# A change to a kernel

A Trainium2 kernel in raw Bass. Each change is traced through the code before it is run; then its result is given, and at the end why.

## The inputs

From the reference program:

~~~python
D_MODEL = 1024
BATCH = 1
SEQ = 256
DEPTH = 2
N_MIXERS = 2
N_HEADS = 16
HEAD_DIM = D_MODEL // N_HEADS
MOBA_BLOCK = 256
MOBA_TOPK = 3
Q_CHUNK = 32
ROPE_THETA = 10000.0
CONV_WIDTH = 3
D_FF = 2816
RMS_EPS = 1e-6
NEG_INF = -1e30
N_CONV_LAYERS = (DEPTH + 1) // 2
N_ATTN_LAYERS = DEPTH // 2
DEPTH_2 = 1
HEAD_DIM_2 = 64
Q_BLOCK = 128
EPS = 1e-6
NEG = -1e30
FORCE_SCORE = 1e4
SB_HEADS = 8
SB_W = SB_HEADS * HEAD_DIM_2
NSA_HEADS = 8
NSA_GROUPS = 2
NSA_HPG = NSA_HEADS // NSA_GROUPS
NSA_W = NSA_HEADS * HEAD_DIM_2
NSA_KV_W = NSA_GROUPS * HEAD_DIM_2
CMP_LEN = 32
CMP_STRIDE = 16
SEL_BLOCK = 64
SEL_TOPN = 4
WINDOW = 256
HGRN_HEADS = 4
HGRN_DK = 128
HGRN_DV = 128
HGRN_K_W = HGRN_HEADS * HGRN_DK
HGRN_V_W = HGRN_HEADS * HGRN_DV
HGRN_CHUNK = 64
N_BRANCH = 3
IN_SPLITS = (SB_W, SB_W, SB_W, NSA_W, 6 * NSA_KV_W, 3 * NSA_HEADS, HGRN_K_W, HGRN_K_W, HGRN_V_W, HGRN_V_W, N_BRANCH * D_MODEL)
IN_WIDTH = sum(IN_SPLITS)
PEER_HEADS = 8
PEER_NKEYS = 128
PEER_TOPK = 16
def setup_inputs(seed=0):
    out = dict(first_inputs(seed))
    for name, value in second_inputs(seed + 1).items():
        if name != "x":
            out[name + "_2"] = value
    return out
def setup_inputs(seed=0):
    import zlib
    import numpy as np
    out = dict(_drawn_inputs(seed))
    spreads = {}
    factors = {'ffn_norm': 3.174,
     'norm_mix_2': 6.92,
     'norm_ffn_2': 64.0,
     'nsa_cmp_pe_2': 31.928,
     'hgrn_norm_2': 24.224,
     'norm_final_2': 8.1}
    for name, (base, spread) in spreads.items():
        noise = np.random.default_rng([zlib.crc32(name.encode()), seed]).standard_normal(out[name].shape)
        drawn = base * np.exp(spread * noise) if base else spread * noise
        out[name] = jnp.asarray(drawn.astype(out[name].dtype))
    for name, factor in factors.items():
        out[name] = (out[name] * factor).astype(out[name].dtype)
    return out
~~~

## The kernel

This version passes the check below. Parts that the changes do not touch are left out, as marked.

~~~python
import numpy as np
import concourse.bass as bass
from concourse import mybir
F32 = mybir.dt.float32
F32R = mybir.dt.float32r
F16 = mybir.dt.float16
U32 = mybir.dt.uint32
ALU = mybir.AluOpType
ACT = mybir.ActivationFunctionType
AX = mybir.AxisListType
P = 128
T = 256
D = 1024
KD = D // P
FF = 2816
NF = FF // P
HD = 64
EPS = 1e-6
NEG = -1e30
SCALE = HD ** -0.5
RING = 3
LEVELS = [1 << l for l in range(8)]
NKEY = 128
TOPK = 16
PH = 8
CMP = 16
SC3 = 384
# ... lines 28 to 44 left out
class Step:
    def __init__(self, s, stride=0, i=None):
        self.s, self.stride, self.i = s, stride, i
    def lin(self, a, b=0):
        v = a * self.s + b
        return v if self.i is None else self.i * (a * self.stride) + v
    def mod(self, n, a=1, b=0):
        assert self.i is None or (a * self.stride) % n == 0
        return (a * self.s + b) % n
class Chain:
    def __init__(self, eng, sem):
        self.eng, self.sem, self.n, self.per, self.i = eng, sem, 0, 0, None
# ... lines 57 to 66 left out
def steps(eng, chain, lo, hi, body, fn, first=0, per=0):
    n = lo
    while n < min(first, hi):
        fn(Step(n))
        n += 1
    turns = (hi - n) // body
    if turns > 1:
        with eng.Fori(0, turns) as i:
            if chain is not None:
                at = chain.n
                chain.i, chain.per = i, per * body
            for u in range(body):
                fn(Step(n + u, body, i))
            if chain is not None:
                assert chain.n - at == per * body, (chain.n - at, per, body)
                chain.n = at + per * body * turns
                chain.i = None
        n += body * turns
    while n < hi:
        fn(Step(n))
        n += 1
def chunk_plan():
    at, out = 0, {}
# ... lines 90 to 96 left out
CH = chunk_plan()
UP0, DOWN0 = CH["peer"], CH["peer"] + NKEY
HALF = NKEY // 2
# ... lines 100 to 105 left out
def build(nc, stream, xT, par, con, alibi_t, wg, wcmpk, wcmpv, peT, subk, fin2, y):
    def sem(name):
        return nc.alloc_semaphore(name)
    def sb(name, shape, dt=F32):
        return nc.alloc_sbuf_tensor(name, shape, dt)
    base = (nc.sbuf_base + 63) // 64 * 64
# ... lines 112 to 129 left out
        def take(self, *dims, parts=P, dt=F32):
            o = self.at
            size = int(np.prod(dims)) // (2 if dt == F16 else 1)
            self.at += (size + 7) // 8 * 8
            assert self.at <= self.end, (self.at, self.end)
            return at(o, *dims, parts=parts, dt=dt)
    l_ = Area(0)
    raw = l_.take(RING, D)
    w_hi, w_lo = l_.take(RING, D, dt=F32R), l_.take(RING, D, dt=F32R)
    x = l_.take(KD, T)
    O_HH = l_.at
# ... lines 141 to 143 left out
    ones, eps, g_both, r_tok = l_.take(T), l_.take(1), l_.take(KD), l_.take(2)
    O_NORM = l_.at
# ... lines 146 to 149 left out
    def con_(name, n=None):
        o = COFF[name]
        return cons[:, o:o + (n or dict(CPARTS)[name])]
# ... lines 153 to 155 left out
    ps = nc.alloc_psum_tensor("ps", [P, 8, 512], F32)
    acc = ps[:, 0:4, :]
# ... lines 158 to 173 left out
    O_OT = m_.at
# ... lines 175 to 189 left out
    wk_s, wv_s = c_.take(16, HD), c_.take(16, HD)
    pe_s = c_.take(32, parts=HD)
# ... lines 192 to 194 left out
    st_s, st_l = at(O_OT, 8, SC3), at(O_OT + 8 * SC3, 8, SC3)
    assert O_OT + 16 * SC3 <= O_HF
    s_ = Area(SCR)
    alibi = s_.take(8, SC3)
# ... lines 199 to 205 left out
    h_o = g_.take(4, T)
# ... lines 207 to 213 left out
    emap = at(A0, NKEY, T)
    assert A0 + T * NKEY <= END
    t_ = Area(A0 + HALF * T, A0 + NKEY * T)
    O_TQ = t_.at
    t_q, t_s = t_.take(PH, T), t_.take(32, NKEY)
    t_1 = at(O_TQ, P // 2, TOPK, 2, dt=F16)
    t_b, t_if = t_.take(32, TOPK), t_.take(32, TOPK, 2, dt=F16)
    t_i = t_.take(32, TOPK).bitcast(U32)
    t_c = t_.take(16, TOPK * TOPK)
    t_g = t_.take(16, TOPK)
    t_w, t_wi, t_wj = (t_.take(16, TOPK).bitcast(U32) for _ in range(3))
# ... lines 225 to 231 stand in the diff
    gate_part = b_.take(2, T, dt=F16)
    iota_b = b_.take(P, 2, dt=F16)
    hot_b, hot_a = b_.take(GT // 2, P, 2, dt=F16), b_.take(2, GT // 2, HALF, 2, dt=F16)
    ez = [(z_hi, z_lo), (at(O_NORM, T, dt=F32R), at(O_NORM + T, T, dt=F32R))]
    y_out = at(O_HH, 2, D)
    fin_row = at(O_HH + 2 * D, D)
    y_sum, y_mean, y_r = (at(O_HH + 3 * D + 8 * i, 2) for i in range(3))
    s_x = sem("x_loaded")
    s_gain = sem("first_weights_loaded")
    s_par = sem("params_loaded")
    s_con = sem("constants_loaded")
# ... lines 243 to 249 stand in the diff
    s_ones = sem("ones_written")
    x_part = sem("x_part_updated")
    sq_part = sem("square_ready")
# ... lines 253 to 271 left out
    z_ready = sem("z_ready")
# ... lines 273 to 276 left out
    s_read = sem("scores_read")
# ... lines 278 to 290 left out
    hg_dve_s, hg_pe_s, hg_act_s = sem("hgrn_vector_stage"), sem("hgrn_tensor_stage"), sem("hgrn_scalar_stage")
# ... lines 292 to 296 left out
    tk_pe, tk_act, tk_dve = sem("topk_tensor_stage"), sem("topk_scalar_stage"), sem("topk_vector_stage")
# ... lines 298 to 300 left out
    tok_done, tok_sum, tok_scaled = sem("token_half_summed"), sem("token_square_sum"), sem("token_mean_square")
    tok_mean, tok_rms, y_normed = sem("token_mean_recip"), sem("token_rms_recip"), sem("y_part_normed")
    s_fin = sem("final_weight_loaded")
    NCH = CH["end"]
    ZB = {"sc": 0, "ffn0": KD, "ffn1": KD + NF, "merge": KD + 2 * NF, "peer": 2 * KD + 2 * NF}
# ... lines 306 to 320 left out
        steps(sp, None, 1, NCH, RING, one, first=4 * RING)
    def split_hi(act, st, a, b):
# ... lines 323 to 327 left out
        nc.scalar.activation(w_hi[:, r, :], raw[:, r, :], ACT.Copy).then_inc(hi_done, 1)
# ... lines 329 to 338 left out
    def walk_act(act, st, a, b):
        act.wait_ge(chunk_done, st.lin(a, b + 1))
# ... lines 341 to 347 left out
    def arrived(pe, st, a, b):
        r = st.mod(RING, a, b)
        pe.wait_ge(lo_done[r], lo_count(st, a, b))
        return r
    def exact(out, lhs, rhs, start, stop, **kw):
        nc.tensor.matmul(out, lhs[0], rhs[0], start=start, stop=False, **kw)
        nc.tensor.matmul(out, lhs[0], rhs[1], start=False, stop=False, **kw)
        return nc.tensor.matmul(out, lhs[1], rhs[0], start=False, stop=stop, **kw)
    def transposed(out, v, unit):
        return nc.tensor.transpose(out, v, unit)
    def wt(r, k):
        return w_hi[:, r, k * P:k * P + P], w_lo[:, r, k * P:k * P + P]
    def up(pe, slot, out, k0=0, nk=KD, rhs=(h_hi, h_lo), r0=0, inc=True, hwait=None):
        for k in range(nk):
            if hwait is not None and k % 2 == 0:
                pe.wait_ge(h_part, hwait + k // 2 + 1)
            ins = exact(out, wt(slot, k0 + k), (rhs[0][:, r0 + k, :], rhs[1][:, r0 + k, :]), k == 0, k == nk - 1)
        if inc:
            ins.then_inc(chunk_done, 1)
    def down(pe, slot, src, first, final):
        for o in range(KD):
            ins = exact(acc[:, o // 2, (o % 2) * T:(o % 2) * T + T], wt(slot, o), src, first and o % 2 == 0,
                        final, skip_group_check=True)
            if final and o % 2 and o < KD - 1:
                ins.then_inc(pair_done, 1)
        ins.then_inc(chunk_done, 1)
    def up_at(name, per, j, u):
# ... lines 375 to 413 stand in the diff
                nc.vector.scalar_tensor_tensor(y_out[:, c, f], acc_tok[:, c, f], y_r[:, c:c + 1], fin_row[:, f],
                                               ALU.mult, ALU.mult).then_inc(y_normed, 1)
    def keep_clock_pe(n, b, cols=T):
        for _ in range(n):
            nc.tensor.matmul(ps[:, b, 0:cols], ones[:, 0:P], ones[:, 0:cols], start=True, stop=True)
    def sums_pe(pe, i, k):
        pe.wait_ge(sq_part, 4 * i + k + 1)
        for j in (2 * k, 2 * k + 1):
            ins = nc.tensor.matmul(ps[:, 7, 0:T], ones[:, 0:P], sq[:, j, :], start=(j == 0), stop=(j == 7))
        if k == 3:
            ins.then_inc(sum_ready, 1)
    def first_pe(pe, i, slot, out, beside=True):
        hi_, lo_ = wide[i]
        for k in range(4):
# ... lines 428 to 430 left out
            for j in (2 * k, 2 * k + 1):
                ins = exact(out, wt(slot, j), (hi_[:, j, :], lo_[:, j, :]), j == 0, j == KD - 1)
        ins.then_inc(chunk_done, 1)
    def folded_pe(v, b):
        for j in range(2):
            ins = nc.tensor.matmul(ps[:, b, 0:T], ones[:, 0:P], v[:, j, :], start=j == 0, stop=j == 1)
        ins.then_inc(sum_ready, 1)
    def r_tok_pe(pe, n, row=rstd):
        pe.wait_ge(r_ready, n)
        for c in range(2):
            ins = nc.tensor.matmul(ps[:, 3, c:c + 1], row[:, c * P:c * P + P], ident[:, 0:1], start=c == 0, stop=c == 1,
                                   skip_group_check=True)
# ... lines 443 to 447 left out
    def gated_pe(pe, name, n, ups, body, free, free_base, i):
        def one(st):
            if st.s < n:
                if st.s >= 2:
                    pe.wait_ge(free, st.lin(1, free_base - 1))
                for u in range(ups):
                    slot = arrived(pe, st, *up_at(name, ups + 1, st.s, u))
# ... lines 455 to 463 left out
            if st.s >= 2:
                pe.wait_ge(z_ready, st.lin(1, ZB[name] - 1))
                r = arrived(pe, st, *down_at(name, ups + 1, n, st.s))
                down(pe, r, gz[st.mod(2)], st.s == 2, st.s == n + 1)
        steps(pe, None, 0, n, body, one, first=3)
# ... lines 469 to 482 left out
    def root_act(act, n):
        act.wait_ge(sum_ready, n + 1)
        nc.scalar.activation(norm_t[:, :], ps[:, 7, 0:T], ACT.Sqrt, bias=eps[:, 0:1], scale=1.0 / D).then_inc(rms_ready, 1)
# ... lines 486 to 546 left out
        both = cons[:, o:o + 2 * T].rearrange("p (a t) -> p a t", a=2)
# ... lines 548 to 550 left out
    def residual_add_dve(dve, stage, last, k):
        if k < 3:
            dve.wait_ge(pair_done, 3 * stage + k + 1)
        else:
            dve.wait_ge(chunk_done, last)
        nc.vector.tensor_tensor(x[:, 2 * k:2 * k + 2, :], x[:, 2 * k:2 * k + 2, :],
                                acc[:, k, :].rearrange("p (a t) -> p a t", a=2), ALU.add).then_inc(x_part, 1)
# ... lines 558 to 560 left out
    def split_pe(pe):
        g, c = TC["p_split"], CH["p_split"]
        for n in range(16):
# ... lines 564 to 570 left out
            ins.then_inc(chunk_done, 1)
# ... lines 572 to 580 left out
    def split_act(act):
# ... lines 582 to 588 left out
        for n in range(16):
            act.wait_ge(chunk_done, CH["p_split"] + n + 1)
# ... lines 591 to 597 left out
            if n == 8:
                act.wait_ge(square_scaled, 1)
                nc.scalar.activation(norm_t, conv_u, ACT.Sqrt, bias=eps[:, 0:1], scale=1.0 / D).then_inc(rms_ready, 1)
# ... lines 601 to 604 left out
    def split_dve(dve, dc):
        last = CH["p_split"]
        r4, r5, both = rstd, rope_a, rope_b
# ... lines 608 to 663 left out
    def split_z(dve, dc, st, name, per, n, last=False):
        hi_, lo_ = gz[st.mod(2)]
        dve.wait_ge(z_full, st.lin(1, ZB[name] + 1))
        if st.s >= 2:
            a, b = down_at(name, per, n, st.s)
            dve.wait_ge(chunk_done, st.lin(a, b + 1))
        dc.link(nc.vector.tensor_copy(hi_, z_f))
        nc.vector.tensor_tensor(lo_, z_f, hi_.bitcast(F32), ALU.subtract).then_inc(z_ready, 1)
# ... lines 672 to 681 left out
    def ffn_dve(dve, dc, name, wname, sems0):
        n = NF
        def one(st, last=False):
# ... lines 685 to 688 left out
            dve.wait_ge(chunk_done, st.lin(a, b + 1))
            if st.s >= 1:
                dve.wait_ge(z_ready, st.lin(1, ZB[name]))
# ... lines 692 to 721 left out
        steps(act, None, 0, NF, 2, one, first=2)
        walk_act(act, Step(NF), *down_at(name, 3, NF, NF))
    def sc_dve(dve, dc):
        def one(st, last=False):
            par = st.mod(2)
            for u in range(3):
# ... lines 728 to 732 left out
                if u == (2 if st.s == 0 else 1):
                    dve.wait_ge(c_copied, st.lin(1, 1))
                    if st.s >= 1:
                        dve.wait_ge(z_ready, st.lin(1))
                    dc.mark(nc.vector.tensor_tensor(rope_b, silu_o, rope_a, ALU.mult))
                    dc.link(nc.vector.tensor_tensor(copied[:, 0, :], bank(par, 0), rstd[:, :], ALU.mult))
            dve.wait_ge(chunk_done, st.lin(a, b + 1))
# ... lines 740 to 746 left out
    def sc_act(act):
        def one(st):
            for u in range(2):
                walk_act(act, st, *up_at("sc", 4, st.s, u))
            if st.s >= 1:
                act.wait_ge(z_ready, st.lin(1))
            nc.scalar.activation(silu_o, bank(st.mod(2), 1), ACT.Copy).then_inc(c_copied, 1)
# ... lines 754 to 771 left out
    def tokens_pe(pe, name, n, src, skip=0):
        g = TC[name] + skip
        for i in range(n // 2):
            pe.wait_ge(tile_copied, g - 1 + i if i < 2 else g - 2 + 2 * i)
            for u in range(2):
# ... lines 777 to 783 left out
                ins.then_inc(chunk_done, 1)
    def tokens_act(act, name, n, skip=0, scale=lambda c: 1.0):
        for i in range(n // 2):
            for u in range(2):
                act.wait_ge(chunk_done, CH[name] + skip + 2 * i + u + 1)
# ... lines 789 to 793 left out
    def copy_heads(act, n):
        src = bank(n % 2, 0)
# ... lines 796 to 808 left out
    def query_act(act):
        for n in range(KD):
            act.wait_ge(chunk_done, CH["pq"] + n + 1)
            nc.scalar.activation(t_q[:, n, :], bank(n % 2, 0), ACT.Copy).then_inc(tile_copied, 1)
# ... lines 813 to 835 left out
    def qk_pe(pe):
# ... lines 837 to 842 left out
        def one(st):
            if st.s >= 2:
                pe.wait_ge(tile_copied, st.lin(1, -1))
            slot = arrived(pe, st, 1, CH["qkv"])
# ... lines 847 to 854 left out
        steps(pe, None, 0, 16, 6, one, first=4)
        swap(Step(16))
        r_tok_pe(pe, 1)
    def qk_act(act):
        def one(st):
            act.wait_ge(chunk_done, st.lin(1, CH["qkv"] + 1))
            if st.s >= 2:
                act.wait_ge(rope_done, st.lin(1, -1))
            nc.scalar.activation(copied[:, st.mod(2), :], bank(st.mod(2), 0), ACT.Copy).then_inc(tile_copied, 1)
            split_hi(act, st, 1, CH["qkv"] + RING)
        steps(act, None, 0, 16, 6, one, first=4)
# ... lines 866 to 875 left out
        steps(dve, dc, 0, 16, 6, one, first=4, per=2)
    def prev(st, n=1):
        return Step(st.s - n, st.stride, st.i)
    def score_bank(base, j):
        return (4, 5, 2, 3)[j % 4] if base == HB["moba"] else 4 + j % 2
    def head_stages_pe(pe, base, q, k, v):
        tb = TB[base]
        def scores(j):
            read = base + j - (2 if base == HB["moba"] else 0)
            if read > 0:
                pe.wait_ge(s_read, read)
# ... lines 887 to 900 left out
        def values(j):
# ... lines 902 to 907 left out
            nc.tensor.matmul(ps[:, p, HD:2 * HD], a_t[:, p, 2 * P:SC3], v(j, 1), start=False,
# ... lines 909 to 921 left out
    def half_of(j):
        return slice(j % 2 * HD, j % 2 * HD + HD)
    def copy_weights(act, base, st):
        act.wait_ge(et_ready, st.lin(1, TB[base] + 1))
        if base + st.s >= 2:
            act.wait_ge(pv_ready, st.lin(1, base - 1))
        nc.scalar.activation(a_t[:, st.mod(2), :], ps[:, 6 + st.mod(2), 0:SC3], ACT.Copy).then_inc(et_copied, 1)
# ... lines 929 to 934 stand in the diff
                    act.wait_ge(et_ready, st.lin(1, TB[base] - 1))
                for c, (lo, hi) in enumerate(((0, P), (P, SC3))):
                    ins = nc.scalar.activation(a_e[:, p, lo:hi], a_s[:, p, lo:hi], ACT.Exp,
# ... lines 938 to 945 stand in the diff
        one(Step(n))
        one(Step(n + 1))
    def soft_dve(dve, dc, base, n, bias, out, loop=True, beside=None):
        def score(st):
            p = st.mod(2)
# ... lines 951 to 953 left out
            for c, (lo, hi) in enumerate(((0, P), (P, SC3))):
                ins = nc.vector.tensor_tensor_reduce(a_s[:, p, lo:hi], ps[:, score_bank(base, st.s), lo:hi],
                                                     bias(st)[:, lo:hi], -SCALE,
                                                     3e38, ALU.add, ALU.min, a_max[:, p, c:c + 1])
            ins.then_inc(s_read, 1)
        def rows(st):
# ... lines 960 to 963 left out
            out(st, ps[:, st.mod(2), 0:2 * HD].rearrange("p (c d) -> p c d", c=2)).then_inc(o_read, 1)
        def one(st):
            if st.s < n:
                score(st)
            if st.s >= 3:
                rows(prev(st, 3))
            if beside is not None:
                beside(dve, st.s)
        steps(dve, dc, 0, n, 2, one, first=4 if loop else n, per=1)
# ... lines 973 to 978 left out
    def gate_pe(pe, g, lo=0, hi=KD):
        if lo == 0 and g >= 2 and g != 5:
            pe.wait_ge(gate_raw, 4 if g == 7 else g - 1)
        r = arrived(pe, Step(g), 1, CH["gm"])
        for k in range(lo, hi):
            ins = exact(ps[:, gate_bank(g), 0:T], wt(r, k), (h_hi[:, k, :], h_lo[:, k, :]), k == 0, k == KD - 1)
        if hi == KD:
            ins.then_inc(chunk_done, 1)
    def gate_act(act, g):
        act.wait_ge(chunk_done, CH["gm"] + g + 1)
        nc.scalar.activation(gate_tile(g), ps[:, gate_bank(g), 0:T], ACT.Copy).then_inc(gate_raw, 1)
        split_hi(act, Step(g), 1, CH["gm"] + RING)
    def gate_dve(dve, g):
# ... lines 992 to 1002 stand in the diff
            if j >= 2:
                pe.wait_ge(logit_ready, j - 1)
            b, l = 6 + j % 2, st_l[:, j, :]
            nc.tensor.matmul(ps[:, b, 0:SC3], con_("behind"), l, start=True, stop=False, skip_group_check=True)
            nc.tensor.matmul(ps[:, b, P:T], ones[:, 0:P], l[:, T:SC3], start=False, stop=True, skip_group_check=True)\
                .then_inc(soft_summed, 1)
        def values(j):
# ... lines 1010 to 1015 left out
            nc.tensor.matmul(ps[:, b, HD:2 * HD], a[:, T:SC3], v(st, 1), start=False, stop=True).then_inc(pv_ready, 1)
# ... lines 1017 to 1041 left out
    def stick_act(act, ac, base, n):
        def soft(st):
            l = st_l[:, st.lin(1), :]
            act.wait_ge(s_read, st.lin(1, base + 1))
# ... lines 1046 to 1054 left out
        for j in range(n):
            soft(Step(j))
            if j in (1, 3, 5):
                gate_act(act, j // 2)
# ... lines 1059 to 1061 left out
        gate_act(act, 3)
        gate_act(act, 4)
        for j in range(n):
            weight(Step(j))
            if j % 4 == 3:
                gate_act(act, 5 + j // 4)
        act.wait_ge(hg_dve_s, 1)
        nc.scalar.activation(h_k, h_tmp, ACT.Exp).then_inc(hg_act_s, 1)
        act.wait_ge(hg_act_s, 3)
        gate_act(act, 7)
# ... lines 1072 to 1078 stand in the diff
            l = st_l[:, j, :]
            nc.vector.scalar_tensor_tensor(l, st_s[:, j, :], 0.0, l, ALU.max, ALU.add).then_inc(soft_whole, 1)
        def logit(j):
            dve.wait_ge(soft_summed, j + 1)
            nc.vector.tensor_tensor(st_l[:, j, :], st_s[:, j, :], ps[:, 6 + j % 2, 0:SC3], ALU.subtract)\
                .then_inc(logit_ready, 1)
        def rows(st):
            dve.wait_ge(pv_ready, st.lin(1, base + 1))
            out(st, ps[:, st.mod(2), 0:2 * HD].rearrange("p (c d) -> p c d", c=2)).then_inc(o_read, 1)
# ... lines 1088 to 1091 left out
        dve.wait_ge(s_read, base + n)
# ... lines 1093 to 1100 left out
        for j in range(n):
            rows(Step(j))
            if j % 4 == 3:
                gate_dve(dve, 6 + j // 4)
    def head_cols(st, o=0):
        return otok[:, :, bass.ds(st.lin(HD, o), HD)]
    def rows_soft(st, o):
        dst = head_cols(st)
# ... lines 1109 to 1142 left out
    def feat_pe(pe, lo, hi):
        for n in range(lo, hi):
            pe.wait_ge(tile_copied, TC["p_feat"] + n - 1)
            up(pe, arrived(pe, Step(n), 1, CH["p_feat"]), ps[:, n % 2, 0:T])
    def feat_act(act, lo, hi):
        for n in range(lo, hi):
            act.wait_ge(chunk_done, CH["p_feat"] + n + 1)
            nc.scalar.activation(hfeat[:, n, :], ps[:, n % 2, 0:T], ACT.Copy).then_inc(tile_copied, 1)
            split_hi(act, Step(n), 1, CH["p_feat"] + RING)
    def feat_dve(dve, lo, hi):
        for n in range(lo, hi):
            walk_dve(dve, Step(n), 1, CH["p_feat"])
# ... lines 1155 to 1161 stand in the diff
            for half in range(2):
                ins = nc.vector.tensor_tensor(
                    dst[half * HD:half * HD + HD, :, :, 0:15], src[:, :, :, half:half + 15],
                    pe_s[:, 16 * half:16 * half + 16].unsqueeze(2).unsqueeze(3).broadcast_to([HD, 16, 2, 15]), ALU.add)
        ins.then_inc(cmp_dve_s, 1)
    def cmp_dve(dve, dc):
        feat_dve(dve, 0, 4)
        dve.wait_ge(cmp_pe_s, 2)
        nc.vector.scalar_tensor_tensor(ce, ps[:, 2, 0:256], SCALE, con_("cmpbias"), ALU.mult, ALU.add)\
# ... lines 1171 to 1184 left out
        dc.link(nc.vector.tensor_tensor(cm2, cm2, con_("rowok").unsqueeze(1).broadcast_to([P, 8, 2]), ALU.mult))
# ... lines 1186 to 1189 left out
        for b in range(2):
            src = ps[:, 2 + b, :].rearrange("p (h c d) -> p h c d", h=4, c=2)
            for c in range(2):
                ins = nc.vector.tensor_copy(
                    otok[:, c, 512 + b * 256:512 + b * 256 + 256].rearrange("p (h d) -> p h d", h=4), src[:, :, c, :])
# ... lines 1195 to 1199 left out
        nc.vector.tensor_tensor(h_tmp, h_lf, hf, ALU.subtract).then_inc(hg_dve_s, 1)
# ... lines 1201 to 1204 left out
        feat_dve(dve, 12, 16)
    def cmp_pe(pe):
        pe.wait_ge(gate_copied, 1)
# ... lines 1208 to 1214 stand in the diff
                             start=(l == 0), stop=(l == 15))
        for l in range(16):
            ins = nc.tensor.matmul(ps[0:HD, 3, 0:HD], blk_v[:, l, :, :].rearrange("p g c -> p (g c)"), wv_s[:, l, :],
# ... lines 1218 to 1268 left out
    def rows_nsa(dc):
        def out(st, o):
            h, branch = st.s // 2, 2 - st.s % 2
            gh = gates.rearrange("p c (h b) -> p b h c", b=3)[:, branch, h, :]
            dst = otok[:, :, 512 + h * HD:512 + h * HD + HD]
# ... lines 1274 to 1280 left out
    def halves(v, lv, a=None):
# ... lines 1282 to 1284 left out
    def compact(v, lv):
        return v.rearrange("p (m u) -> p m u", u=LEVELS[lv])
    o_acc = ps[:, 0:2, :].rearrange("p a t -> p (a t)").rearrange("p (a t) -> p a t", a=4)
    def hg_act(act):
        for lv, L in enumerate(LEVELS):
# ... lines 1290 to 1298 left out
            if lv == 0:
                gate_act(act, 12)
# ... lines 1301 to 1304 left out
            gate_act(act, 13 + lv)
        gate_act(act, 21)
        act.wait_ge(lv_added, len(LEVELS))
        nc.scalar.activation(h_tmp, o_acc, ACT.Square).then_inc(hg_act_s, 1)
        gate_act(act, 22)
# ... lines 1310 to 1318 stand in the diff
            walk_act(act, Step(e), 1, CH["br"])
    def hg_pool(pool):
        def values(lv):
# ... lines 1322 to 1328 left out
        for lv in range(2, len(LEVELS)):
            values(lv)
    def hg_dve(dve, dc):
        def widen(lv):
            dve.wait_ge(lv_exp, lv)
            for_c, for_r = halves(h_c, lv - 1), halves(h_r, lv - 1)
            L = LEVELS[lv - 1]
# ... lines 1336 to 1340 left out
        def decay(lv):
            p = lv % 2
            dve.wait_ge(lv_exp, lv + 1)
            q, k = compact(lv_q[:, p, :], lv), compact(lv_k[:, p, :], lv)
            nc.vector.tensor_tensor(q, q, halves(hq, lv)[1], ALU.mult)
            nc.vector.tensor_tensor(k, k, halves(h_k, lv)[0], ALU.mult).then_inc(lv_ready, 1)
        def mask(lv):
# ... lines 1348 to 1351 left out
            src = ps[:, 2 + p, :].rearrange("p (a t) -> p a t", a=4)
            if lv < len(LEVELS) - 1:
                m = con_("pairs")[:, lv * P - P:lv * P] if lv else ident
                m = m.unsqueeze(1).broadcast_to([P, 4, P])
                ins = nc.vector.tensor_tensor(lv_a[:, p], src, m, ALU.mult)
            else:
                ins = nc.vector.tensor_copy(lv_a[:, p], src)
            ins.then_inc(lv_masked, 1)
# ... lines 1360 to 1372 stand in the diff
            gate_dve(dve, 12 + lv)
        gate_dve(dve, 21)
        gate_dve(dve, 22)
        dve.wait_ge(lv_added, len(LEVELS))
        dc.link(nc.vector.tensor_tensor(h_o, o_acc, hg, ALU.mult))
        gate_dve(dve, 23)
        dve.wait_ge(hg_act_s, 6)
        dc.link(nc.vector.tensor_tensor(h_o, h_o, h_tmp, ALU.mult))
        dc.link(nc.vector.tensor_copy(oT_hi[:, 8:12, :], h_o))
        nc.vector.tensor_tensor(oT_lo[:, 8:12, :], h_o, oT_hi[:, 8:12, :].bitcast(F32), ALU.subtract)\
            .then_inc(hg_dve_s, 1)
# ... lines 1384 to 1387 left out
    def hg_pe(pe):
        pe.wait_ge(o_read, HB["end"])
        pe.wait_ge(ot_split, 8)
# ... lines 1391 to 1397 stand in the diff
            pe.wait_ge(lv_masked, lv + 1)
            pe.wait_ge(lv_copied, lv + 1)
            for a in range(4):
                ins = nc.tensor.matmul(halves(o_acc, lv, a)[1], lv_i[:, p, a * P:a * P + P],
                                       compact(lv_a[:, p, a, :], lv), start=False, stop=lv == len(LEVELS) - 1,
                                       skip_group_check=True)
            ins.then_inc(lv_added, 1)
        for lv in range(len(LEVELS)):
            p = lv % 2
            if lv >= 2:
                pe.wait_ge(lv_copied, lv - 1)
            pe.wait_ge(lv_values, lv + 1)
# ... lines 1410 to 1417 stand in the diff
                pe.wait_ge(lv_masked, lv - 1)
            else:
                pe.wait_ge(gate_raw, 13 + lv)
            for a in range(4):
                ins = nc.tensor.matmul(ps[:, 2 + p, a * P:a * P + P], lv_k[:, p, a * P:a * P + P],
                                       lv_q[:, p, a * P:a * P + P], start=True, stop=True)
# ... lines 1424 to 1429 stand in the diff
            else:
                added(lv - 1)
        gate_pe(pe, 22)
        added(len(LEVELS) - 1)
# ... lines 1434 to 1436 left out
        for b in range(2):
            ins = nc.tensor.matmul(ps[:, 2 + b, :], ones[:, 0:P], tmp2[:, b * 512:b * 512 + 512], start=True, stop=True)
# ... lines 1439 to 1442 left out
    def merge_pe(pe):
        for e, (i, m) in enumerate(BR):
            if i == 3:
                pe.wait_ge(z_ready, ZB["merge"] + m + 1)
                down(pe, arrived(pe, Step(e), 1, CH["br"]), ez[m % 2], m == 0, m == KD - 1)
# ... lines 1448 to 1453 left out
            if i == 2:
                pe.wait_ge(hg_dve_s, 4)
# ... lines 1456 to 1461 left out
    def branch_dve(dve, dc, e):
        i, m = BR[e]
        b = BRANCHES.index(e)
        z, src = sg0[:, 2 * m:2 * m + 2, :], ps[:, branch_bank(e), :].rearrange("p (a t) -> p a t", a=2)
        dve.wait_ge(chunk_done, CH["br"] + e + 1)
        dve.wait_ge(sg_ready, i + 1)
        if i == 0:
            nc.vector.tensor_tensor(z, z, src, ALU.mult).then_inc(branch_taken, 1)
            return
        g = sg12[:, (i - 1) * KD + 2 * m:(i - 1) * KD + 2 * m + 2, :]
        nc.vector.tensor_tensor(part, g, src, ALU.mult).then_inc(branch_taken, 1)
        dve.wait_ge(branch_taken, b + 1)
        dc.link(nc.vector.tensor_tensor(z, z, part, ALU.add))
    def merged_dve(dve, dc, j):
        hi_, lo_ = ez[j % 2]
        dc.link(nc.vector.tensor_copy(hi_, sg0[:, j, :]))
        nc.vector.tensor_tensor(lo_, sg0[:, j, :], hi_.bitcast(F32), ALU.subtract).then_inc(z_ready, 1)
    def merge_dve(dve, dc):
        for e, (i, m) in enumerate(BR):
# ... lines 1481 to 1485 left out
            if i == 3 and m + 2 < KD:
                dve.wait_ge(chunk_done, CH["br"] + e + 1)
# ... lines 1488 to 1490 left out
    def peer_turn_pe(pe):
# ... lines 1492 to 1495 left out
        ins.then_inc(tk_pe, 1)
    def peer_scores_pe(pe):
        pe.wait_ge(tile_copied, TC["pq"] + KD)
# ... lines 1499 to 1513 stand in the diff
            rs = range(lo, min(lo + 8, rows))
            for at0 in (0, 8):
                for r in rs:
                    dc.mark(nc.vector.max(best[:, r, at0:at0 + 8], src[:, r, :]))
                    yield us
                dc.need()
                for r in rs:
                    dc.mark(nc.vector.max_index(where[:, r, at0:at0 + 8], best[:, r, at0:at0 + 8], src[:, r, :]))
                    yield us
                dc.need()
                for r in rs if at0 == 0 else ():
                    dc.mark(nc.vector.match_replace(src[:, r, :], best[:, r, 0:8], src[:, r, :], -3e38))
                    yield us
                dc.need()
    def peer_top(dve, dc):
        dve.wait_ge(tk_act, 8)
        yield from top16(dc, 32, t_s, t_b, t_i, 0.22)
        dc.mark(nc.vector.tensor_copy(t_16, con_("iota16").unsqueeze(2).broadcast_to([P, TOPK, 2])))
# ... lines 1532 to 1592 left out
    def take_gates(dve, half, st):
        dve.wait_ge(gm_done, st.lin(1, NB * half + 1))
        v = emap_of(half, st)
        nc.vector.scalar_tensor_tensor(v, ps[:, 6 + st.mod(2), :].rearrange("p (t a) -> p a t", t=GT), 1.0 / GSCALE, v, ALU.mult, ALU.mult)\
            .then_inc(gm_taken, 1)
    def gates_of_batch_pe(pe, half, st):
# ... lines 1599 to 1601 left out
        for q in range(GT):
            out = ps[:, 6 + st.mod(2), q * HALF:q * HALF + HALF]
# ... lines 1604 to 1607 left out
    def expert_up_pe(pe, st, a, b):
        if a * st.s + b >= 2:
            pe.wait_ge(gelu_done, st.lin(a, b - 1))
        up(pe, arrived(pe, st, a, b + UP0), ps[:, 4 + st.mod(2, a, b), 0:T],
           hwait=HP[6] if a * st.s + b == 0 else None)
    def expert_down_pe(pe, st, a, b):
        n = a * st.s + b
# ... lines 1615 to 1621 stand in the diff
        peer_turn_pe(pe)
        def second(st):
            for u in range(2):
                expert_up_pe(pe, st, 2, HALF + u)
            gates_of_batch_pe(pe, 0, st)
        steps(pe, None, 0, NB, 6, second, first=2)
        def third(st):
            for u in range(2):
                expert_down_pe(pe, st, 2, u)
            gates_of_batch_pe(pe, 1, st)
        steps(pe, None, 0, NB - 1, 6, third, first=2)
# ... lines 1633 to 1640 stand in the diff
            nc.scalar.activation(emap[:, st.lin(1), :], ps[:, 4 + st.mod(2), 0:T], ACT.Gelu).then_inc(gelu_done, 1)
            split_hi(act, st, 1, UP0 + RING)
        steps(act, None, 0, 48, 6, one)
        act.wait_ge(tk_dve, 1)
        nc.scalar.activation(t_g, t_g, ACT.Exp).then_inc(tk_act, 1)
        steps(act, None, 48, HALF, 6, one)
        act.wait_ge(tk_pe, 9)
        nc.scalar.activation(iota_b, con_("iota").unsqueeze(2).broadcast_to([P, P, 2]), ACT.Copy)
        nc.scalar.activation(idx, ps[:, 0:2, 0:T], ACT.Copy)
        nc.scalar.activation(gate_full, ps[:, 2, 0:T], ACT.Copy, scale=GSCALE).then_inc(tk_act, 1)
        steps(act, None, HALF, NKEY, 6, one)
        def z(st, gates=None):
            if st.s >= 2:
                act.wait_ge(chunk_done, st.lin(1, DOWN0 - 1))
            if gates is not None:
                act.wait_ge(gm_taken, gates)
            nc.scalar.activation(ez[st.mod(2)][0], emap[:, st.lin(1), :], ACT.Copy).then_inc(ez_hi, 1)
            if st.s >= 2:
                split_hi(act, st, 1, DOWN0 - 2 + RING)
        z(Step(0), NB)
        steps(act, None, 1, HALF, 6, z, first=2)
        z(Step(HALF), 2 * NB)
        steps(act, None, HALF + 1, NKEY - RING, 6, z)
        for n in range(NKEY - RING, NKEY):
            z(Step(n))
    def peer_dve(dve, dc):
# ... lines 1667 to 1682 left out
        steps(dve, dc, 0, NB, 6, second, first=1, per=2)
        walk_dve(dve, Step(NKEY - 1), 1, UP0)
        take_gates(dve, 0, Step(NB - 1))
        def z_rest(st, a, b):
            p = st.mod(2, a, b)
            dve.wait_ge(ez_hi, st.lin(a, b + 1))
            nc.vector.tensor_tensor(ez[p][1], emap[:, st.lin(a, b), :], ez[p][0].bitcast(F32), ALU.subtract)\
                .then_inc(z_ready, 1)
        z_rest(Step(0), 1, 0)
        def third(st, last=False):
# ... lines 1693 to 1701 left out
        steps(dve, dc, 0, NB - 1, 6, third, first=1, per=2)
        third(Step(NB - 1), last=True)
        take_gates(dve, 1, Step(NB - 1))
        def fourth(st):
            z_rest(st, 1, 0)
            walk_dve(dve, st, 1, DOWN0 - 2)
        steps(dve, None, HALF, NKEY - RING, 6, fourth)
        for n in range(NKEY - RING, NKEY):
            fourth(Step(n))
    HP = {5: 0, 6: 4}
    with nc.Block() as block:
# ... lines 1713 to 1721 left out
            sp.wait_ge(s_y, 16 * 4)
        @block.gpsimd
        def _(pool):
# ... lines 1725 to 1741 stand in the diff
        def _(pe):
            pe.wait_ge(s_ones, 2)
            keep_clock_pe(8, 5)
            gated_pe(pe, "sc", KD, 3, 6, z_full, 0, 0)
            gated_pe(pe, "ffn0", NF, 2, 2, up_scaled, 0, 1)
# ... lines 1747 to 1757 left out
            gated_pe(pe, "ffn1", NF, 2, 2, up_scaled, NF, 3)
# ... lines 1759 to 1840 left out
def constants():
# ... lines 1842 to 1871 left out
    alibi = np.stack([np.where(k <= t, -s * (t - k), NEG) / SCALE for s in slopes], 1).astype(np.float32)
# ... lines 1873 to 1966 left out
~~~

## The check

Each version is built for the chip and then run in the instruction-level simulator with its race detector on. The run must end, and the outputs must be finite and agree with the reference within bounds. A version can fail by a data race, a semaphore race, a deadlock, NaN or inf, wrong values, a read of memory that it has not written, or a refusal by the build. The simulator fills memory that was never written with NaN and refuses most reads of bytes that still belong to an earlier tile. The race detector takes semaphore waits and drains, with what follows from them, as order. Queue order serves between TensorE's matmuls and transposes, except in the row-tile case below; on another engine it does not order a compute instruction's write after an earlier compute instruction's read, whatever the distance. It also counts as data races, when nothing orders them, two engines on one PSUM bank and 32-partition quadrant, reads included; two matmuls from different row tiles of one tiling mode into one bank and quadrant; and two Pool instructions in which different Q7 cores both read or both write the same 16 partitions, the cores being counted from each operand's start partition. A wait on an engine's compute instruction covers its earlier compute instructions. Most reads of SBUF or PSUM bytes last written under another tensor's name are refused, padding included.

## Change 1, to the kernel above

~~~diff
--- before.py
+++ after.py
@@ -225,7 +225,7 @@
     t_wf, t_16 = t_.take(2, 16, TOPK, dt=F16), t_.take(TOPK, 2, dt=F16)
     t_m = t_.take(16, 1)
     t_key = t_.take(3, 2, P)
-    keys_s = t_.take(2 * NKEY)
+    keys_s = t_.take(NKEY)
     b_ = Area(O_CONS + COFF["swap"], O_CONS + COFF["rowok"])
     idx = b_.take(2, T, dt=F16)
     gate_full = b_.take(T)
@@ -243,7 +243,6 @@
     s_small = sem("gate_weights_loaded")
     s_cmp = sem("compression_loaded")
     s_keys = sem("sub_keys_loaded")
-    keys_zeroed = sem("sub_keys_zeroed")
     ring_full = [sem(f"ring_full{r}") for r in range(RING)]
     chunk_done = sem("chunk_multiplied")
     pair_done = sem("last_down_pair_summed")
@@ -375,39 +374,49 @@
         return per, CH[name] + u - min(j, 2)
     def down_at(name, per, n, j):
         return per, CH[name] + (per - 3 if j < n else -2 if j == n else -per - 1)
+    def last_downs_pe(pe):
+        n = NKEY - 2
+        slots = {}
+        for c in range(2):
+            for u in range(2):
+                if c == 0:
+                    pe.wait_ge(z_ready, ZB["peer"] + n + u + 1)
+                    slots[u] = arrived(pe, Step(n + u), 1, DOWN0)
+                z = [v[:, c * P:c * P + P] for v in ez[u]]
+                for lhs, rhs, last in ((z[0], w_hi, False), (z[0], w_lo, False), (z[1], w_hi, u == 1)):
+                    for h in range(2):
+                        ins = nc.tensor.matmul(acc[:, 2 * c + h, :], lhs, rhs[:, slots[u], h * 512:h * 512 + 512],
+                                               start=False, stop=last, skip_group_check=True)
+            ins.then_inc(tok_done, 1)
     def x_tokens_pe(pe):
         for c in range(2):
             for k in range(KD):
                 nc.tensor.matmul(acc[:, 2 * c + k // 4, k % 4 * P:k % 4 * P + P], x[:, k, c * P:c * P + P], ident,
                                  start=k % 4 == 0, stop=False, skip_group_check=True)
-    def down_tokens(pe, slot, src, final):
+    def down_tokens(pe, slot, src):
         for c in range(2):
             z = [v[:, c * P:c * P + P] for v in src]
-            for lhs, rhs, last in ((z[0], w_hi, False), (z[0], w_lo, False), (z[1], w_hi, final)):
+            for lhs, rhs in ((z[0], w_hi), (z[0], w_lo), (z[1], w_hi)):
                 for h in range(2):
                     ins = nc.tensor.matmul(acc[:, 2 * c + h, :], lhs, rhs[:, slot, h * 512:h * 512 + 512],
-                                           start=False, stop=last, skip_group_check=True)
-            if final:
-                ins.then_inc(tok_done, 1)
-        if not final:
-            ins.then_inc(chunk_done, 1)
+                                           start=False, stop=False, skip_group_check=True)
+        ins.then_inc(chunk_done, 1)
     def final_act(act):
+        nc.scalar.activation(y_r[:, 0:1], eps[:, 0:1], ACT.Sqrt)
         for c in range(2):
             act.wait_ge(tok_done, c + 1)
             nc.scalar.activation(y_out[:, c, :], acc_tok[:, c, :], ACT.Square, accum_out=y_sum[:, c:c + 1])\
                 .then_inc(tok_sum, 1)
-        for c in range(2):
             act.wait_ge(tok_mean, c + 1)
             nc.scalar.activation(y_r[:, c:c + 1], y_mean[:, c:c + 1], ACT.Sqrt).then_inc(tok_rms, 1)
     def final_dve(dve):
+        dve.wait_ge(s_fin, 16)
         for c in range(2):
             dve.wait_ge(tok_sum, c + 1)
             nc.vector.tensor_scalar(y_sum[:, c:c + 1], y_sum[:, c:c + 1], 1.0 / D, EPS, ALU.mult, ALU.add)\
                 .then_inc(tok_scaled, 1)
             dve.wait_ge(tok_scaled, c + 1)
             nc.vector.reciprocal(y_mean[:, c:c + 1], y_sum[:, c:c + 1]).then_inc(tok_mean, 1)
-        dve.wait_ge(s_fin, 16)
-        for c in range(2):
             dve.wait_ge(tok_rms, c + 1)
             for h in range(2):
                 f = slice(h * 512, h * 512 + 512)
@@ -929,6 +938,8 @@
     def soft_act(act, base, n, loop=True, beside=None):
         def one(st):
             p = st.mod(2)
+            if st.s >= 2:
+                copy_weights(act, base, prev(st, 2))
             if st.s < n:
                 act.wait_ge(s_read, st.lin(1, base + 1))
                 if TB[base] + st.s >= 2:
@@ -938,8 +949,6 @@
                                                bias=a_max[:, p, c:c + 1], scale=-1.0,
                                                accum_out=a_sum[:, st.lin(1, base), c:c + 1])
                 ins.then_inc(e_ready, 1)
-            if st.s >= 2:
-                copy_weights(act, base, prev(st, 2))
             if beside is not None:
                 beside(act, st.s)
         steps(act, None, 0, n, 2, one, first=2 if loop else n)
@@ -992,11 +1001,11 @@
         walk_dve(dve, Step(g), 1, CH["gm"])
     def stick_pe(pe, base, n, q, k, v):
         def scores(j):
-            pe.wait_ge(s_read, base + j)
+            pe.wait_ge(s_read, base + max(j - 2, 0))
             for s in (j, j + 1):
-                nc.tensor.matmul(ps[:, 4 + s % 2, 0:T], k(s)[:, 0:P], q(s), start=True, stop=True)
+                nc.tensor.matmul(ps[:, 4 + s % 4, 0:T], k(s)[:, 0:P], q(s), start=True, stop=True)
             for s in (j, j + 1):
-                nc.tensor.matmul(ps[:, 4 + s % 2, T:SC3], k(s)[:, P:T], q(s)[:, P:T], start=True, stop=True)\
+                nc.tensor.matmul(ps[:, 4 + s % 4, T:SC3], k(s)[:, P:T], q(s)[:, P:T], start=True, stop=True)\
                     .then_inc(s_ready, 1)
         def sums_behind(j):
             pe.wait_ge(soft_whole, j + 1)
@@ -1072,7 +1081,7 @@
     def stick_dve(dve, dc, base, n, out):
         def mask(st):
             dve.wait_ge(s_ready, st.lin(1, base + 1))
-            nc.vector.scalar_tensor_tensor(st_s[:, st.lin(1), :], ps[:, 4 + st.mod(2), 0:SC3], SCALE, con_("strict"),
+            nc.vector.scalar_tensor_tensor(st_s[:, st.lin(1), :], ps[:, 4 + st.mod(4), 0:SC3], SCALE, con_("strict"),
                                            ALU.mult, ALU.add).then_inc(s_read, 1)
         def whole(j):
             dve.wait_ge(soft_ready, j + 1)
@@ -1155,7 +1164,7 @@
     def cmp_blocks_dve(dve, dc):
         dc.mark(nc.vector.memset(blk_k, 0.0))
         dc.link(nc.vector.memset(blk_v, 0.0))
-        dve.wait_ge(s_cmp, 16 * 4)
+        dve.wait_ge(s_cmp, 16 * 7)
         dve.wait_ge(heads_scaled, NWIDE // 4)
         for dst, hd in ((blk_k, 24), (blk_v, 26)):
             src = heads[0:HD, hd:hd + 2, :].rearrange("p g (c l) -> p l g c", l=16)
@@ -1208,7 +1217,7 @@
         pe.wait_ge(heads_scaled, NWIDE // 4)
         pe.wait_ge(h_part, HP[5] + 4)
         feat_pe(pe, 0, 2)
-        pe.wait_ge(s_cmp, 16 * 4)
+        pe.wait_ge(s_cmp, 16 * 7)
         pe.wait_ge(cmp_dve_s, 1)
         for l in range(16):
             nc.tensor.matmul(ps[0:HD, 2, 0:32], wk_s[:, l, :], blk_k[:, l, :, :].rearrange("p g c -> p (g c)"),
@@ -1310,9 +1319,9 @@
         act.wait_ge(hg_pe_s, 2)
         nc.scalar.activation(h_tmp.rearrange("p a t -> p (a t)"), ps[:, 2:4, :].rearrange("p a t -> p (a t)"), ACT.Ln,
                              bias=eps[:, 0:1], scale=1.0 / P).then_inc(hg_act_s, 1)
+        gate_act(act, 23)
         act.wait_ge(hg_act_s, 5)
         nc.scalar.activation(h_tmp, h_tmp, ACT.Exp, scale=-0.5).then_inc(hg_act_s, 1)
-        gate_act(act, 23)
         act.wait_ge(gate_raw, 3 * KD)
         for e, v in enumerate((sg0, sg12[:, 0:KD, :], sg12[:, KD:2 * KD, :])):
             nc.scalar.activation(v, v, ACT.Sigmoid).then_inc(sg_ready, 1)
@@ -1360,13 +1369,14 @@
         dve.wait_ge(hg_dve_s, 1)
         dve.wait_ge(hg_act_s, 3)
         nc.vector.tensor_tensor(h_o, hq, h_k, ALU.mult).then_inc(hg_dve_s, 1)
+        decay(0)
         dve.wait_ge(hg_pe_s, 1)
-        nc.vector.tensor_tensor(h_o.rearrange("p a t -> p (a t)"), ps[:, 6:8, :].rearrange("p a t -> p (a t)"),
+        nc.vector.tensor_tensor(h_o.rearrange("p a t -> p (a t)"), ps[:, 0:2, :].rearrange("p a t -> p (a t)"),
                                 hi.rearrange("p a t -> p (a t)"), ALU.mult).then_inc(hg_dve_s, 1)
         for lv in range(len(LEVELS) + 1):
             if lv + 1 < len(LEVELS):
                 widen(lv + 1)
-            if lv < len(LEVELS):
+            if 0 < lv < len(LEVELS):
                 decay(lv)
             if lv >= 1:
                 mask(lv - 1)
@@ -1391,7 +1401,7 @@
         pe.wait_ge(hg_dve_s, 2)
         o2 = h_o.rearrange("p a t -> p (a t)")
         for b in range(2):
-            ins = nc.tensor.matmul(ps[:, 6 + b, :], ones[:, 0:P], o2[:, b * 512:b * 512 + 512], start=True, stop=True)
+            ins = nc.tensor.matmul(ps[:, b, :], ones[:, 0:P], o2[:, b * 512:b * 512 + 512], start=True, stop=True)
         ins.then_inc(hg_pe_s, 1)
         def added(lv):
             p, L = lv % 2, LEVELS[lv]
@@ -1410,8 +1420,6 @@
             for a in range(4):
                 ins = transposed(ps[:, 4 + p, a * P:a * P + P], lv_v[:, p, a * P:a * P + P], ident)
             ins.then_inc(lv_turned, 1)
-            if lv == 0:
-                pe.wait_ge(hg_dve_s, 3)
             gate_pe(pe, 14 + lv, 0, KD // 2)
             pe.wait_ge(lv_ready, lv + 1)
             if lv >= 2:
@@ -1424,6 +1432,7 @@
             ins.then_inc(lv_scored, 1)
             gate_pe(pe, 14 + lv, KD // 2, KD)
             if lv == 0:
+                pe.wait_ge(hg_dve_s, 3)
                 for b in range(2):
                     nc.tensor.matmul(ps[:, b, :], ident, o2[:, b * 512:b * 512 + 512], start=True, stop=False,
                                      skip_group_check=True)
@@ -1499,15 +1508,20 @@
         pe.wait_ge(rtok_copied, 3)
         pe.wait_ge(s_keys, 32)
         for c in range(2):
-            for a in range(PH):
-                ins = nc.tensor.matmul(ps[:, 4 * c + a // 2, (a % 2) * T:(a % 2) * T + T], t_q[:, a, c * P:c * P + P],
-                                       keys_s, start=True, stop=True)
-                if a % 2:
-                    ins.then_inc(tk_pe, 1)
+            for g in range(2):
+                for a in range(4 * g, 4 * g + 4):
+                    for h in range(2):
+                        rows = slice(h * HD, h * HD + HD)
+                        ins = nc.tensor.matmul(ps[:, 4 * c + 2 * h + g, a % 4 * NKEY:a % 4 * NKEY + NKEY],
+                                               t_q[rows, a, c * P:c * P + P], keys_s[rows, :], start=True, stop=True)
+                        if a % 4 == 3:
+                            ins.then_inc(tk_pe, 1)
     def peer_top_act(act):
         for b in range(8):
             act.wait_ge(tk_pe, b + 1)
-            nc.scalar.activation(t_s[:, 4 * b:4 * b + 4, :], ps[:, b, :].rearrange("p (r k) -> p r k", r=4),
+            c, g, h = b // 4, b // 2 % 2, b % 2
+            rows = t_s[:, 16 * c + 8 * g:16 * c + 8 * g + 8, :].rearrange("p (a h) k -> p a h k", h=2)[:, :, h, :]
+            nc.scalar.activation(rows, ps[:, 4 * c + 2 * h + g, :].rearrange("p (r k) -> p r k", r=4),
                                  ACT.Copy, scale=r_tok[:, b // 4:b // 4 + 1]).then_inc(tk_act, 1)
     def top16(dc, rows, src, best, where, us):
         for lo in range(0, rows, 8):
@@ -1615,7 +1629,7 @@
         if n == 0:
             x_tokens_pe(pe)
         pe.wait_ge(z_ready, st.lin(a, b + ZB["peer"] + 1))
-        down_tokens(pe, arrived(pe, st, a, b + DOWN0), ez[st.mod(2, a, b)], n == NKEY - 1)
+        down_tokens(pe, arrived(pe, st, a, b + DOWN0), ez[st.mod(2, a, b)])
     def peer_pe(pe):
         pe.wait_ge(tk_act, 8)
         steps(pe, None, 0, HALF, 6, lambda st: expert_up_pe(pe, st, 1, 0), first=2)
@@ -1633,8 +1647,8 @@
         expert_down_pe(pe, Step(HALF - 2), 1, 0)
         gates_of_batch_pe(pe, 1, Step(NB - 1))
         expert_down_pe(pe, Step(HALF - 1), 1, 0)
-        steps(pe, None, HALF, NKEY - 1, 6, lambda st: expert_down_pe(pe, st, 1, 0))
-        expert_down_pe(pe, Step(NKEY - 1), 1, 0)
+        steps(pe, None, HALF, NKEY - 2, 6, lambda st: expert_down_pe(pe, st, 1, 0))
+        last_downs_pe(pe)
     def peer_act(act):
         def one(st):
             act.wait_ge(chunk_done, st.lin(1, UP0 + 1))
@@ -1725,17 +1739,14 @@
             nc.gpsimd.memset(eps, EPS).then_inc(s_ones, 1)
             nc.gpsimd.memset(ones[:, :], 1.0).then_inc(s_ones, 1)
             pool.dma_start(wg_s, wg).then_inc(s_small, 16)
-            pool.wait_ge(chunk_done, CH["ffn1"] + NF)
-            pool.dma_start(wk_s, wcmpk).then_inc(s_cmp, 16)
-            pool.dma_start(wv_s, wcmpv).then_inc(s_cmp, 16)
-            pool.dma_start(pe_s, peT).then_inc(s_cmp, 16)
-            pool.dma_start(alibi, alibi_t).then_inc(s_cmp, 16)
+            for i, (dst, src) in enumerate([(wk_s, wcmpk), (wv_s, wcmpv), (pe_s, peT)] +
+                                           [(alibi[:, 2 * k:2 * k + 2, :], alibi_t[:, 2 * k:2 * k + 2, :]) for k in range(4)]):
+                pool.wait_ge(chunk_done, CH["ffn1"] + 7 * i + 7)
+                pool.dma_start(dst, src).then_inc(s_cmp, 16)
             hg_pool(pool)
             pool.wait_ge(chunk_done, CH["pq"])
-            nc.gpsimd.memset(keys_s, 0.0).then_inc(keys_zeroed, 1)
-            pool.wait_ge(keys_zeroed, 1)
-            pool.dma_start(keys_s[0:HD, 0:NKEY], subk[0, :, :]).then_inc(s_keys, 16)
-            pool.dma_start(keys_s[HD:P, NKEY:2 * NKEY], subk[1, :, :]).then_inc(s_keys, 16)
+            for h in range(2):
+                pool.dma_start(keys_s[h * HD:h * HD + HD, :], subk[h, :, :]).then_inc(s_keys, 16)
             pool.wait_ge(chunk_done, DOWN0)
             pool.dma_start(fin_row, fin2).then_inc(s_fin, 16)
         @block.tensor
~~~

### Trace

1. The hunks in order:
 - `keys_s` halves to `NKEY` columns, and `keys_zeroed` goes.
 - `last_downs_pe` takes over expert chunks 126 and 127; `down_tokens` loses `final`.
 - `final_act` and `final_dve` work one token half at a time, with a new `Sqrt` into `y_r[:, 0:1]`.
 - `soft_act` runs `copy_weights` before the Exp.
 - Stick scores rotate over PSUM banks 4 to 7 (was 4, 5), and `mask` follows.
 - `s_cmp` totals 112 (was 64) from seven DMAs started along `ffn1`.
 - `gate_act(act, 23)` moves ahead of the last hg Exp.
 - `decay(0)` moves earlier, the hg ones-sum goes from banks 6, 7 to 0, 1, and the wait on `hg_dve_s` 3 moves later.
 - Peer scores use 64-row matmuls into regrouped banks, and the ACT copy is regrouped to match.
 - The key DMAs lose their memset.

2. Peer scores. Does K=64 put two row tiles into one bank? The bank is `4 * c + 2 * h + g`: c=0 gives h=0 banks 0, 1 and h=1 banks 2, 3; c=1 gives 4, 5 and 6, 7. Each bank gets one row tile. Operands `t_q[rows, ...]` and `keys_s[rows, :]` start on the same partition, 0 or 64. Increments come at a=3 and a=7 for h=0 then h=1, so increment number b is c=b//4, g=b//2%2, h=b%2, as ACT decodes it. The old row for (c, a, h) was 16c+2a+h. The new view gives 16c+8g+2(a%4)+h, which is equal (c=1, a=5, h=1: 27 both ways). `tk_pe` still reaches 8. Values and banks agree.

3. Keys without the memset. Is any byte read unwritten? The DMAs fill partitions 0:64 and 64:128 with all 128 columns, and exactly those are read after `s_keys` 32. The wait on `chunk_done` CH["pq"] that guarded the memset now guards the DMAs. The zero half has no reader left. Closed.

4. Last downs. n=126. Step 125 is the last to increment, so `chunk_done` tops out at DOWN0+126. Does anything printed need more? `z(Step(127))` waits for 127+DOWN0-1 = DOWN0+126, which is reached. The ring loader needs at most the chunk three before 127. `z_ready` 127 and 128 come from `z_rest`, behind `ez_hi`. Chunks 126 and 127 occupy different ring slots, `ez[u]` matches parity because 126 is even, and nothing overwrites them afterwards. `ins.then_inc(tok_done, 1)` sits in the c loop after both u, so `tok_done` c+1 means banks 2c and 2c+1 are complete. `steps` from 64 to 126 makes 10 turns of 6 plus 2, and stride 6 is divisible by 2 and 3.

5. Final halves. ACT c=0: Square, `tok_sum` 1, then wait `tok_mean` 1. DVE: `tok_scaled` 1, reciprocal, `tok_mean` 1, wait `tok_rms` 1. ACT's Sqrt meets that, and DVE normalises; there is no cycle. Could engines meet in a bank? While PE writes banks 2, 3, ACT reads 0, 1; while DVE reads 0, 1, ACT reads 2, 3. The Trainium skill says a collision is counted per bank and quadrant, and these banks are distinct. The new Sqrt writes `y_r[:, 0:1]`, and so does the later Sqrt. The second waits on `tok_mean`, which follows `tok_sum`, an ACT increment after the dummy, so the two are ordered. The old reads of those bytes by the expert ups precede DOWN0, which ACT has already waited beyond. `eps` is positive and long written. `y_normed` keeps its c, h order.

6. `soft_act`. At s the copy waits `et_ready` TB+s-1, the same value the Exp already needed. It also waits `pv_ready` base+s-3, the values of head s-4. Can PE be blocked on Exp s before those? They need `et_copied` of s-4, made at step s-2. Under the staged pipeline nothing among the printed waits ties head s-4 to Exp s. PE's exact step order is left out; the lag of four heads leaves room. No fault shown.

7. Stick scores. For j=0, 2, 4, 6 the waits are base+0, 0, 2, 4. Heads j and j+1 reuse the banks of j-4 and j-3, needing j-2 reads: at j=6 heads 6, 7 use banks 6, 7 after heads 2, 3, and 4 reads suffice. Heads s and s+4 have one parity, so a bank sees one half. `sums_behind` also writes bank 6+j%2; is head 6 or 7 still being read? It waits `soft_whole` 1, which DVE raises only after `dve.wait_ge(s_read, base + n)`, so all eight masks are done. `st.mod(4)` in `mask` needs unrolled steps or a stride divisible by 4. The calling lines and `gate_bank` are left out; ACT's twin loop is a Python `for`. Some earlier users of banks 6, 7 before stick are likewise not printed.

8. `s_cmp`. Seven DMAs give 112, and both printed waits ask 16*7. The first starts at `ffn1`+7 instead of +22: could old readers of `wk_s` bytes be alive? Chunk 6 needed `lo_done`, behind DVE's and ACT's splits inside `ffn1`, so attention work on both engines precedes it. `alibi` slices of two heads cover 0 to 7 and start at +28 or later. The last wait, +49, lies within ffn1's 66 chunks. No live buffer is shown there.

9. hg sums. Banks 0, 1 are written after `o_read` HB["end"], so the value rows have been read. DVE reads them and raises `hg_dve_s` 3, and PE waits for 3 immediately before the identity matmul into the same banks. The relocated wait thus closes the new hazard; gate 14's old need for it came from banks 6, 7, which the sum no longer touches. `decay(0)` waits `lv_exp` 1 and reads `hq` and `h_k`, which nothing overwrites. `widen(1)` waited the same count. Does ACT's first level need `hg_dve_s` 3? Its lines are left out; nothing printed says so. `decay` runs once per level, so `lv_ready` still counts levels.

10. Gate 23. The move makes ACT wait for PE's gate 23 before the Exp. `gate_dve(dve, 23)` on DVE already precedes its wait for `hg_act_s` 6, and PE's gate needs `gate_raw` 22, already given by gate 21. PE's call site is left out; no printed wait ties it to that Exp.

11. Weighing. No certain fault was met. The riskiest new access is the stick score in banks 6, 7, shared with `sums_behind`; `dve.wait_ge(s_read, base + n)` ahead of `whole` closes it. Residual risk lies in unprinted bank users and pipeline order. The forecast is a pass.

Verdict before the run: it passes the check (chance of passing: 77 in 100).

### Result

The version passed the check. It also gave the right result on a Trainium2 chip.

## Why change 1 passed

A near version failed with a data race:

~~~text
PsumBankConflict: PSUM bank conflict (core 0): PE WRITE(ps) and the earlier PE WRITE(ps) both use PSUM bank 0, partitions 0-31, and nothing orders them: the earlier instruction is PE instruction #7485 and engine PE is only synchronized with PE instructions through #7482. PSUM collision: two Tensor Engine matmuls from different row tiles (stationary operands at SBUF partitions 0 and 64, tiling mode 64x128) write the same PSUM bank quadrant (partitions 0-127 and 0-127) without ordering. The PE array runs different row tiles of one tiling mode concurrently; on trn2 this is NRT error 1004 (PSUM_COLLISION) at 4 or more fp32 columns per matmul and silently wrong sums at 1-2 columns.
[cut]
~~~

From that version to this one:

~~~diff
--- before.py
+++ after.py
@@ -1509,18 +1509,18 @@
         pe.wait_ge(s_keys, 32)
         for c in range(2):
-            for a0 in (0, 4):
-                for turned in range(2):
-                    for i in range(4):
-                        a, h = a0 + i % 2 * 2 + i // 2, (i + turned) % 2
+            for g in range(2):
+                for a in range(4 * g, 4 * g + 4):
+                    for h in range(2):
                         rows = slice(h * HD, h * HD + HD)
-                        o = (a % 2) * T + h * NKEY
-                        ins = nc.tensor.matmul(ps[:, 4 * c + a // 2, o:o + NKEY], t_q[rows, a, c * P:c * P + P],
-                                               keys_s[rows, :], start=True, stop=True)
-                        if turned and i >= 2:
+                        ins = nc.tensor.matmul(ps[:, 4 * c + 2 * h + g, a % 4 * NKEY:a % 4 * NKEY + NKEY],
+                                               t_q[rows, a, c * P:c * P + P], keys_s[rows, :], start=True, stop=True)
+                        if a % 4 == 3:
                             ins.then_inc(tk_pe, 1)
     def peer_top_act(act):
         for b in range(8):
             act.wait_ge(tk_pe, b + 1)
-            nc.scalar.activation(t_s[:, 4 * b:4 * b + 4, :], ps[:, b, :].rearrange("p (r k) -> p r k", r=4),
+            c, g, h = b // 4, b // 2 % 2, b % 2
+            rows = t_s[:, 16 * c + 8 * g:16 * c + 8 * g + 8, :].rearrange("p (a h) k -> p a h k", h=2)[:, :, h, :]
+            nc.scalar.activation(rows, ps[:, 4 * c + 2 * h + g, :].rearrange("p (r k) -> p r k", r=4),
                                  ACT.Copy, scale=r_tok[:, b // 4:b // 4 + 1]).then_inc(tk_act, 1)
     def top16(dc, rows, src, best, where, us):
~~~

The place most easily broken is the peer score rewrite, where each 128-row matmul becomes two of 64 rows. Halves h=0 and h=1 start at SBUF partitions 0 and 64, so they are different row tiles. The message and the Trainium skill's PSUM page give the rule: such matmuls may not write one bank and quadrant unordered, and issue order does not separate them.

The line that keeps it right is `ps[:, 4 * c + 2 * h + g, a % 4 * NKEY:a % 4 * NKEY + NKEY]`. For c=0, h=0 uses banks 0 and 1 and h=1 uses banks 2 and 3; c=1 uses 4, 5 and 6, 7. No bank sees both halves.

The near version wrote `ps[:, 4 * c + a // 2, o:o + NKEY]`, with h only moving the column. Its first five (a, h) are (0, 0), (2, 1), (1, 0), (3, 1), (0, 1). The third and fifth both use bank 0, from rows 0 and 64, with only a bank 1 matmul between. They are the likely pair in the message, which names bank 0, PE instruction #7485 and partitions 0 and 64. Its `turned` interleaving ordered nothing.

ACT's `rows` view puts the regrouped banks back at row 16c+2a+h, so the values stay right.

The trace in hindsight. The forecast was right. Step 2 decided it: one row tile per bank, and the index maps agree when recounted (c=1, a=5, h=1 gives row 27 both ways).



Steps resting on left-out lines include 4 (the ring loader), 5 (what the `y_r` bytes held before), 6 (PE's step order), 7 (`gate_bank`, the calls of `mask` and `whole`, some earlier users of banks 6 and 7), 8 (other users of the loaded bytes), 9 (gate 14's banks, ACT's first level, "nothing overwrites") and 10 (PE's call of gate 23). The simulator pass settles these doubts for its race and deadlock rules. The chip's right result supports the values, but does not prove each order.

To carry over. When a 128-row TensorE matmul is split into 64-row halves, list the PSUM bank and quadrant of every half: different row tiles that write one quadrant need different banks, a real wait or an explicit drain, because other columns of one bank, or one matmul in between, do not separate them.
